# A change to a kernel

A Trainium2 kernel in raw Bass. Each change is traced through the code before it is run; then its result is given, and at the end why.

## The inputs

From the reference program:

~~~python
D_MODEL = 1024
BATCH = 1
SEQ = 1024
DEPTH = 1
CHUNK = 64
Q_BLOCK = 128
HEAD_DIM = 64
DA_HEADS = 4
DA_VDIM = 2 * HEAD_DIM
DA_QK_WIDTH = DA_HEADS * 2 * HEAD_DIM
DA_WIDTH = DA_HEADS * DA_VDIM
SB_HEADS = 8
SB_WIDTH = SB_HEADS * HEAD_DIM
MIX_WIDTH = DA_WIDTH + SB_WIDTH
IN_WIDTH = 2 * DA_QK_WIDTH + DA_WIDTH + 3 * SB_WIDTH
ROPE_THETA = 500000.0
ROPE_DIM = HEAD_DIM // 4
PEER_HEADS = 8
PEER_QDIM = 256
PEER_HALF = PEER_QDIM // 2
N_KEYS = 128
N_EXPERTS = N_KEYS * N_KEYS
PEER_TOPK = 16
PEER_TOKEN_BLOCK = 128
EPS = 1e-6
kernel_name = "hybrid_diffattn_stickbreaking_peer"
_drawn_inputs = setup_inputs
def setup_inputs(seed: int = 0) -> dict:
    key = jax.random.key(seed)
    ks = jax.random.split(key, 12)
    f32 = jnp.float32
    nrm = lambda k, shp, sc: jax.random.normal(k, shp, f32) * sc
    return {
        "x": nrm(ks[0], (BATCH, SEQ, D_MODEL), 1.0),
        "norm1_g": 1.0 + nrm(ks[1], (DEPTH, D_MODEL), 0.02),
        "w_in": nrm(ks[2], (DEPTH, D_MODEL, IN_WIDTH), D_MODEL ** -0.5),
        "da_qk_norm_g": 1.0 + nrm(ks[3], (DEPTH, 2, HEAD_DIM), 0.02),
        "da_lambda": nrm(ks[4], (DEPTH, 4, HEAD_DIM), 0.1),
        "da_subln_g": 1.0 + nrm(ks[5], (DEPTH, DA_VDIM), 0.02),
        "w_out": nrm(ks[6], (DEPTH, MIX_WIDTH, D_MODEL), MIX_WIDTH ** -0.5),
        "norm2_g": 1.0 + nrm(ks[7], (DEPTH, D_MODEL), 0.02),
        "peer_wq": nrm(ks[8], (DEPTH, D_MODEL, PEER_HEADS * PEER_QDIM), D_MODEL ** -0.5),
        "peer_keys": nrm(ks[9], (DEPTH, PEER_HEADS, 2, N_KEYS, PEER_HALF), PEER_HALF ** -0.5),
        "peer_u": nrm(ks[10], (DEPTH, N_EXPERTS, D_MODEL), D_MODEL ** -0.5),
        "peer_v": nrm(ks[11], (DEPTH, N_EXPERTS, D_MODEL), PEER_HEADS ** -0.5),
    }
def setup_inputs(seed=0):
    import zlib
    import numpy as np
    out = dict(_drawn_inputs(seed))
    spreads = {}
    factors = {'da_lambda': 126.824, 'da_subln_g': 2.898, 'norm2_g': 4.259}
    for name, (base, spread) in spreads.items():
        noise = np.random.default_rng([zlib.crc32(name.encode()), seed]).standard_normal(out[name].shape)
        drawn = base * np.exp(spread * noise) if base else spread * noise
        out[name] = __import__('jax').numpy.asarray(drawn.astype(out[name].dtype))
    for name, factor in factors.items():
        out[name] = (out[name] * factor).astype(out[name].dtype)
    return out
~~~

## The kernel

This version passes the check below. Parts that the changes do not touch are left out, as marked.

~~~python
import concourse.bass as bass
from concourse import mybir
from contextlib import ExitStack
F = mybir.dt.float32
R = mybir.dt.float32r
U32 = mybir.dt.uint32
ACT = mybir.ActivationFunctionType
ALU = mybir.AluOpType
AX = mybir.AxisListType
P = 128
T = 1024
D = 1024
C = D // P
TB = T // P
HALF = 512
PEER_HEADS = 8
K = 16
NK = 128
PICKS = PEER_HEADS * K
GB = 2
# ... lines 21 to 23 left out
def project(nc, a_hi, a_lo, ident, iota, neg_half, ident_d, iota_d, cos_d, sin_d, x_d, norm_g_d, w_d, qk_g_d,
            q_hi_d, q_lo_d, k_hi_d, k_lo_d, v_d, mask_raw, mask, unit, lam, sub_g, mask_da_d, mask_sb_d, lam_d, sub_g_d, first_pair, pair_in):
    G = 6
    ITEMS = 8
    HD = 64
    NH = HALF // HD
    ROT = HD // 4 // 2
    with ExitStack() as c:
        def sb(name, shape, dt=F):
            return c.enter_context(nc.sbuf_tensor(name, shape, dt))
        def sem(name):
            return c.enter_context(nc.semaphore(name))
# ... lines 36 to 97 left out
        def _(sp):
# ... lines 99 to 112 left out
            def store(n):
# ... lines 114 to 116 left out
                if what[0] == "v":
                    cols = slice(0, HALF) if what == "va" else slice(HALF, D)
                    sp.dma_start(v_d[k * P:(k + 1) * P, cols], st[:, m % 2]).then_inc(v_out[m % 2], 16)
                    return
                cols = slice((k % 2) * HALF, (k % 2) * HALF + HALF)
                pair = k // 2 + (4 if what[1] == "b" else 0)
                hi_d, lo_d = (q_hi_d, q_lo_d) if what[0] == "q" else (k_hi_d, k_lo_d)
                sp.dma_start(hi_d[pair][:, cols], st_hi[:, m % 2].bitcast(F)).then_inc(qk_out[m % 2], 16)
                sp.wait_ge(st_lo_ok, m + 1)
                sp.dma_start(lo_d[pair][:, cols], st_lo[:, m % 2].bitcast(F)).then_inc(qk_out[m % 2], 16)
# ... lines 127 to 332 left out
                    dve.tensor_tensor(t[0], q1, co, ALU.mult)
                    dve.tensor_tensor(t[1], q2, si, ALU.mult)
                    dve.tensor_tensor(t[2], q2, co, ALU.mult)
                    dve.tensor_tensor(t[3], q1, si, ALU.mult).then_inc(rot_mul, 1)
                    dve.wait_ge(rot_mul, m + 1)
                    dve.tensor_tensor(q1, t[0], t[1], ALU.subtract)
                    dve.tensor_tensor(q2, t[2], t[3], ALU.add).then_inc(rot_ok, 1)
            store_lows(0, 2 * ITEMS)
            dve.tensor_copy(unit[:, :], ident[:, :])
            dve.tensor_copy(mask[:, :, :], mask_raw[:, :, :])
            store_lows(2 * ITEMS, len(stores))
        @block.tensor
        def _(pe):
            def turn_x(tb):
                pe.wait_ge(xs_ok, tb + 1)
                if tb >= 2:
                    pe.wait_ge(lo_ok, tb - 1)
                for ch in range(C):
                    last = pe.transpose(tr_ps[:, tb % 2, ch], x[:, tb % 4, ch * P:(ch + 1) * P], ident[:, :])
                last.then_inc(tr_ok, 1)
            def item(g, k):
                n = ITEMS * g + k
                if 4 <= n < 4 + 2 * ITEMS:
                    pe.wait_ge(copied, n - 3)
                if n >= 4 + 2 * ITEMS:
                    pe.wait_ge(st_ok, stores_until(n - 4))
                    if (n - 4) // ITEMS in (3, 4):
                        pe.wait_ge(st_lo_ok, lows_until("qb" if (n - 4) // ITEMS == 3 else "kb", (n - 4) % ITEMS))
                s = g % 2
                if g in (3, 4):
                    wide = slice((k % 2) * HALF, (k % 2) * HALF + HALF)
                    cols = slice(k // 2 * P, k // 2 * P + P)
                    passes = [(w[:, s, ch, cols], a[:, ch, wide]) for ch in range(C)
                              for w, a in ((w_hi, a_hi), (w_hi, a_lo), (w_lo, a_hi))]
                else:
                    rows = slice(k * P, (k + 1) * P)
                    passes = [(a[:, ch, rows], w[:, s, ch]) for ch in range(C)
                              for a, w in ((a_hi, w_hi), (a_lo, w_hi), (a_hi, w_lo))]
                for m, (l, r) in enumerate(passes):
                    if n == 0 and m % 6 == 0:
                        pe.wait_ge(w_first_lo if m < 12 else w_lo_ok, m // 6 % 2 + 1)
                    last = pe.matmul(pr_ps[:, n % 4], l, r, start=m == 0, stop=m == len(passes) - 1)
                last.then_inc(pr_ok, 1)
            def turn_heads(which, pair):
                pe.wait_ge(rot_ok, 2 * which + 2)
                if pair >= 2:
                    pe.wait_ge(st_lo_ok, lows_until("ka" if which else "qa", 2 * (pair - 2) + 1))
                elif which:
                    pe.wait_ge(st_lo_ok, lows_until("qa", 2 * (pair + 2) + 1))
                for tb in range(TB):
                    last = pe.transpose(tr_ps[:, pair % 2, tb],
                                        qk[:, which, tb, pair * P:(pair + 1) * P], ident[:, :])
                last.then_inc(qt_ok, 1)
            pe.wait_ge(small_in, 32)
            for tb in range(TB):
                turn_x(tb)
                if tb >= 1:
                    pe.wait_ge(lo_ok, tb)
                    item(0, tb - 1)
            for g in range(G):
                if g:
                    pe.wait_ge(w_lo_ok, 4 * g + 2)
                for k in range(ITEMS - 1 if g == 0 else 0, ITEMS):
                    if g == 0:
                        pe.wait_ge(lo_ok, k + 1)
                    item(g, k)
                    if g in (2, 3) and k % 2:
                        turn_heads(g - 2, k // 2)
EXPERT_SIGNALS = (
    "u_in", "u_hi_ok", "u_lo_ok", "q_ok", "top_ok3", "sc_out", "hid_ok", "gate_mm", "gate_ok", "dotted0",
    "late_dotted0", "last_out0", "hid_out0", "pick_ok", "v_in", "a_in0", "g_in", "gated", "v_hi_ok", "v_lo_ok",
    "v_lo_first", "act_hi_ok", "act_lo_ok", "act_lo_first", "x_in3", "small_in3",
    "first_lo_pool", "w_in3", "w_hi_ok3", "w_lo_ok3", "pr_ok3",
    "h_added", "h_out", "ss_ok3", "var_ok3", "rstd_ok3", "xs_ok3", "tr_ok3", "hi_ok3", "lo_ok3", "sc_ok",
# ... lines 407 to 414 stand in the diff
        self.banks = c.enter_context(nc.psum_tensor("banks", [P, 8, HALF], F))
        COLS, J, DENSE = 2, 4, TB - GB
        with ExitStack() as routing:
            def sb(name, shape, dt=F):
                return routing.enter_context(nc.sbuf_tensor(name, shape, dt))
            self.gain = sb("gain3", [P, D])
            self.w_raw = sb("w_raw3", [P, C, HALF])
            self.xs = sb("xs", [P, 2, D])
            self.keysT = sb("keysT", [P, 2 * PEER_HEADS, NK])
            self.w_hi = sb("w_hi3", [P, 2, C, HALF], R)
            self.w_lo = sb("w_lo3", [P, 2, C, HALF], R)
            self.h = sb("h", [P, TB, D])
            self.key_top = self.h[:, 0].rearrange("p (b n k) -> p b n k", b=4, k=K)
            self.key_ix = self.h[:, 1].bitcast(U32).rearrange("p (b n k) -> p b n k", b=4, k=K)
        with ExitStack() as experts:
            def sb(name, shape, dt=F):
                return experts.enter_context(nc.sbuf_tensor(name, shape, dt))
            self.u_raw = sb("u_raw", [P, C, P])
            self.u_hi, self.u_lo = [], []
            for n in range(2):
                self.u_hi.append(sb(f"u_hi{n}", [P, C, P], R))
                self.u_lo.append(sb(f"u_lo{n}", [P, C, P], R))
            self.row_hot = sb("row_hot", [P, 2, 8, NK])
            self.found_odd = sb("found_odd", [P, GB, D])
            self.hid = sb("hid", [P, 2, TD])
            self.row_t = sb("row_t", [P, P])
            self.col_t = sb("col_t", [P, P])
            self.g_t = sb("g_t", [P, P])
            sb("rest_of_row", [P, P])
            self.score = sb("score", [P, 2 * PEER_HEADS, NK])
            self.found = sb("found", [P, GB, D])
            self.stage = sb("stage", [P, 2, NK, 64])
            self.top = sb("top", [P, PEER_HEADS, 2, K])
            self.top_ix = sb("top_ix", [P, PEER_HEADS, 2, K], U32)
            self.top_ixf = sb("top_ixf", [P, PEER_HEADS, 2, K])
            self.pick_part = sb("pick_part", [P, 2, PEER_HEADS, K], U32)
            self.expert = sb("expert", [P, 2, PEER_HEADS, K])
            self.best = sb("best", [P, PEER_HEADS, K])
            self.pick = sb("pick", [P, PEER_HEADS, K], U32)
            self.share = sb("share", [P, PEER_HEADS, K])
            self.pick_u = sb("pick_u", [P, GB, PICKS], U32)
            self.pick_share = sb("pick_share", [P, GB, PICKS])
        with ExitStack() as last:
            def sb(name, shape, dt=F):
                return last.enter_context(nc.sbuf_tensor(name, shape, dt))
            a_hi01 = sb("act_hi01", [P, COLS, TD], R)
            a_lo01 = sb("act_lo01", [P, COLS, TD], R)
            self.acc = sb("acc", [P, DENSE, D])
            found3 = sb("found4_3", [P, GB, D])
            found1 = sb("found4_1", [P, GB, D])
            found0 = sb("found4_0", [P, GB, D])
            self.v_raw = sb("v_raw", [P, COLS, D])
            with ExitStack() as low:
                a_lo00 = low.enter_context(nc.sbuf_tensor("act_lo00", [P, COLS, TD], R))
            self.act_first = sb("act_first", [P, COLS, TD])
            act1 = sb("act_in1", [P, COLS, TD])
            self.gate_in = sb("gate_in", [P, TD // 64, J, 64])
            act0 = sb("act_in0", [P, COLS, TD])
            a_hi1 = sb("act_hi1", [P, J, TD], R)
            a_lo1 = sb("act_lo1", [P, J, TD], R)
            sb("rest_of_stage", [P, 512])
            a_hi00 = sb("act_hi00", [P, COLS, TD], R)
        c.enter_context(nc.sbuf_tensor("room", [P, 33920], F))
        def small(name, shape):
            return c.enter_context(nc.sbuf_tensor(name, shape, F))
        self.tick3 = small("tick3", [P, 4])
        self.ss = small("ss3", [P, TB])
        self.rstd = small("rstd3", [P, TB])
        self.total = small("total", [P, 2, PEER_HEADS])
        self.tick = small("tick", [P, 1])
        self.lag = (6, 11)
        self.late = (7, 12)
        self.act_in = (act0, act1)
        self.a_hi = ((a_hi00[:, :, :], a_hi01[:, :, :]), (a_hi1[:, 0:COLS], a_hi1[:, COLS:J]))
        self.a_lo = ((a_lo00[:, :, :], a_lo01[:, :, :]), (a_lo1[:, 0:COLS], a_lo1[:, COLS:J]))
# ... lines 490 to 499 left out
        self.dotted = [sem("dotted0"), sem("dotted1")]
        self.late_dotted = [sem("late_dotted0"), sem("late_dotted1")]
        self.last_out = [sem("last_out0"), sem("last_out1")]
        self.hid_out = [sem("hid_out0"), sem("hid_out1")]
        self.pick_ok = sem("pick_ok")
        self.v_in = sem("v_in")
        self.a_in = [sem("a_in0"), sem("a_in1")]
# ... lines 507 to 509 left out
        self.v_lo_ok = sem("v_lo_ok")
        self.v_lo_first = sem("v_lo_first")
# ... lines 512 to 514 left out
def route(nc, block, sem, m, a_hi, a_lo, x_first, ident, x_d, w_out_d, norm_g_d, wq_d, keysT_d, h_d, uT_d, score_d):
# ... lines 516 to 520 left out
    rest = xs[:, 1, 0:HALF].rearrange("p (b n) -> p b n", b=4)
# ... lines 522 to 530 left out
    first_lo = [sem("first_lo_pool"), sem("first_lo_dve")]
# ... lines 532 to 554 left out
    def _(sp):
# ... lines 556 to 570 left out
        for tb in range(TB):
            sp.wait_ge(added, TB + tb + 1)
            sp.dma_start(h_d[tb * P:(tb + 1) * P, :], h[:, tb]).then_inc(h_out, 16)
# ... lines 574 to 654 left out
    def _(dve):
# ... lines 656 to 694 left out
        def first_eight(key):
# ... lines 696 to 700 left out
            for b in range(4):
                last = dve.match_replace(rest[:, b], top[:, b, key, 0:8], sc_ps[:, 0, b], LOW)
# ... lines 703 to 705 left out
        def second_eight(key):
            reached(rest_ok, key + 1, 2)
            for b in range(4):
                last = dve.max(top[:, b, key, 8:16], rest[:, b])
            last.then_inc(eight_ok, 1)
            reached(eight_ok, 2 * key + 2, 3)
            for b in range(4):
                last = dve.max_index(top_ix[:, b, key, 8:16], top[:, b, key, 8:16], rest[:, b])
# ... lines 714 to 725 left out
    def _(pe):
        def out_item(g, tb):
# ... lines 728 to 730 left out
            rows = slice(tb * P, (tb + 1) * P)
            passes = [(a[:, ch, rows], w[:, g % 2, ch]) for ch in range(C)
# ... lines 733 to 746 left out
        def query_item(n):
# ... lines 748 to 751 left out
            cols = slice(k // 2 * P, k // 2 * P + P)
            passes = [(w[:, g % 2, ch, cols], a[:, ch, wide]) for ch in range(C)
# ... lines 754 to 786 left out
def hidden(nc, block, sem, m, x_hi, x_lo, x_first, iota, iota16, ident, side_hot, uT_d, u_d, v_d, score_d, hid_d, gate_d,
# ... lines 788 to 793 left out
    PARTS = 4
# ... lines 795 to 803 left out
    LATE = m.late
    COLS = 2
# ... lines 806 to 809 left out
    found = (m.found, m.found_odd)
# ... lines 811 to 831 left out
    stage_out = [sem("stage_out0"), sem("stage_out1")]
# ... lines 833 to 838 left out
    found_in = [[sem("found_in0"), sem("found_odd_in0")], [sem("found_in1"), sem("found_odd_in1")]]
    dotted = m.dotted
    late_in = [sem("late_in0"), sem("late_in1")]
    late_dotted = m.late_dotted
    def ranked_at(tb):
        if isinstance(tb, int) and tb < EARLY:
            return SHORT * tb
        return SHORT * EARLY + RANKS * (tb - EARLY)
    def late(g):
# ... lines 848 to 851 left out
    def _(sp):
        def load_u(j):
            sp.dma_start(u_raw[:, :, :], uT_d[bass.ds(j, 1)].rearrange("o p c i -> p (o c) i"))\
                .then_inc(u_in, 16)
        def load_scores(tb):
            sp.dma_start(score[:, :, :],
                         score_d[bass.ds(tb - EARLY, 1)].rearrange("o t (h n) -> t (o h) n", n=NK))\
                .then_inc(score_in, 16)
        def store_gates(tb, s, n):
            cols = slice(n * NK // PARTS, (n + 1) * NK // PARTS)
            sp.wait_ge(gate_ok, (tb - GB) * SLOTS + s + PER)
            sp.dma_start(gate_d[bass.ds(2 * (tb - GB) + s // PER, 1), :, cols].rearrange("o i j t -> i (o j) t"),
                         stage[:, s // PER, cols]).then_inc(stage_out[s // PER], 16)
        def load_first_rows():
# ... lines 866 to 869 left out
            for x, rows in ((0, m.act_first), (1, m.act_in[1])):
                sp.dma_start(rows[:, :, :], hid_d[COLS * x:COLS * x + COLS].rearrange("j i t -> i j t"))\
                    .then_inc(m.a_in[x], 16)
        def load_first():
            sp.dma_start(m.gate_in[:, 0:EARLY_Q], gate_d[0:EARLY_Q, :, 0:2 * COLS].rearrange("q i j t -> i q j t"))\
                .then_inc(m.g_in, 16)
            sp.dma_start(m.v_raw[:, :, :], v_d[0:COLS].rearrange("j i d -> i j d")).then_inc(m.v_in, 16)
            for g in range(GB):
                sp.wait_ge(late_dotted[g], LATE[g])
            sp.dma_start(m.found4[1][:, :, :], v_d[COLS:2 * COLS].rearrange("j i d -> i j d"))\
                .then_inc(m.v_in, 16)
        def body(tb, phase, ahead, last):
            for s in range(SLOTS):
# ... lines 883 to 892 left out
                sp.dma_start(hid_d[bass.ds(j, 1)].rearrange("o i t -> i (o t)"),
# ... lines 894 to 896 left out
                elif s < PARTS and phase > GB:
# ... lines 898 to 909 left out
    def _(act):
        def exponents(tb):
            act.wait_ge(ranked, ranked_at(tb) + (5 if isinstance(tb, int) and tb < EARLY else 10))
# ... lines 913 to 925 left out
        def high_first():
            for x, rows in ((0, m.act_first), (1, m.act_in[1])):
# ... lines 928 to 931 left out
                act.activation(m.a_hi[0][x][:, :, 0:EARLY_T], rows[:, :, 0:EARLY_T],
                               ACT.Copy).then_inc(m.a_hi_ok, 1)
        def high_first_v():
            act.wait_ge(m.v_in, 32)
            for j in range(2 * COLS):
                act.activation(x_hi[:, j], (m.v_raw if j < COLS else m.found4[1])[:, j % COLS],
# ... lines 938 to 972 left out
        for g in range(GB):
            act.wait_ge(dotted[g], PICKS - LATE[g])
            act.wait_ge(late_dotted[g], LATE[g])
        act.activation(pick_act[:, :, :], pick_act[:, :, :], ACT.Gelu).then_inc(m.pick_ok, 1)
    @block.gpsimd
    def _(pool):
# ... lines 979 to 982 left out
        def gather(g, n):
            if n >= 2:
                pool.wait_ge(dotted[g], n - 1)
            elif n == 0:
                pool.wait_ge(kept, g + 1)
            pool.indirect_dma_start(found[n % 2][:, g], None, u_d,
                                    bass.IndirectOffsetOnAxis(ap=pick_u[:, g, n:n + 1], axis=0))\
                .then_inc(found_in[g][n % 2], 16)
        def gather_late(g, n):
            if n:
                pool.wait_ge(late_dotted[g], n)
            else:
                pool.wait_ge(looked, LOOKS * blocks)
            k = PICKS - LATE[g] + n
            pool.indirect_dma_start(late(g), None, u_d,
                                    bass.IndirectOffsetOnAxis(ap=pick_u[:, g, k:k + 1], axis=0))\
                .then_inc(late_in[g], 16)
        def body(tb, phase, last):
            for s in range(SLOTS):
                j = tb * SLOTS + s
                for g in range(GB):
                    if LAG[g] <= j < LAG[g] + PICKS - LATE[g]:
# ... lines 1005 to 1016 left out
        pool.tensor_tensor(x_lo[:, 2], m.found4[1][:, 0], x_hi[:, 2].bitcast(F),
                           ALU.subtract).then_inc(m.v_lo_ok, 1)
    @block.vector
    def _(dve):
# ... lines 1021 to 1034 left out
        def short(tb):
            return isinstance(tb, int) and tb < EARLY
# ... lines 1037 to 1212 left out
        def dot(g, n):
            dve.wait_ge(found_in[g][n % 2], 16 * (n // 2 + 1))
            dve.scalar_tensor_tensor(out=found[n % 2][:, g], in0=found[n % 2][:, g], scalar=1.0, in1=x_first[:, g],
                                     op0=ALU.mult, op1=ALU.mult,
                                     accum_out=pick_act[:, g, bass.ds(n, 1)]).then_inc(dotted[g], 1)
        def dot_late(g, n):
            k = PICKS - LATE[g] + n
            dve.wait_ge(late_in[g], 16 * (n + 1))
            dve.scalar_tensor_tensor(out=late(g), in0=late(g), scalar=1.0, in1=x_first[:, g],
                                     op0=ALU.mult, op1=ALU.mult,
                                     accum_out=pick_act[:, g, k:k + 1]).then_inc(late_dotted[g], 1)
        def first_lows():
            for j in (0, 1, 3):
                dve.wait_ge(m.v_hi_ok, j + 1)
                dve.tensor_tensor(x_lo[:, j], (m.v_raw if j < COLS else m.found4[1])[:, j % COLS],
                                  x_hi[:, j].bitcast(F), ALU.subtract).then_inc(m.v_lo_first, 1)
        def first_gates():
            for x, rows in ((0, m.act_first), (1, m.act_in[1])):
                dve.wait_ge(m.a_in[x], 16)
                dve.wait_ge(m.g_in, 16)
                a = rows[:, :, 0:EARLY_T].rearrange("p j (q t) -> p j q t", t=STAGE)
                dve.tensor_tensor(a, a, m.gate_in[:, 0:EARLY_Q, COLS * x:COLS * x + COLS]
# ... lines 1235 to 1307 left out
def load_pair(sp, n, buffers, q_hi_d, q_lo_d, k_hi_d, k_lo_d, loaded):
    HD = 64
    q_both, k_hi, k_lo = buffers
    for part in range(2):
        rows = slice(part * HD, part * HD + HD)
        for half, q_d in enumerate((q_hi_d, q_lo_d)):
            here = slice(half * HD, half * HD + HD)
            sp.dma_start(q_both[here, part].bitcast(F), q_d[n][rows]).then_inc(loaded, 16)
            sp.dma_start(k_hi[here, part].bitcast(F), k_hi_d[n][rows]).then_inc(loaded, 16)
            sp.dma_start(k_lo[here, part].bitcast(F), k_lo_d[n][rows]).then_inc(loaded, 16)
def attend(nc, ident, neg_half, mask, unit, lam, sub_g, mix_hi, mix_lo, q_hi_d, q_lo_d, k_hi_d, k_lo_d,
           v_d, first_pair, pair_in, w_first, first_in, w_out_d):
    HEADS_A = 4
    HEADS_B = 8
    HD = 64
# ... lines 1323 to 1335 left out
    with ExitStack() as c:
        def sb(name, shape, dt=F):
            return c.enter_context(nc.sbuf_tensor(name, shape, dt))
        def sem(name):
            return c.enter_context(nc.semaphore(name))
# ... lines 1341 to 1368 left out
        v_in = [sem("v_in_a"), sem("v_in_b")]
# ... lines 1370 to 1411 left out
        def _(sp):
            def load(n):
                load_pair(sp, n, pairs[n % 2], q_hi_d, q_lo_d, k_hi_d, k_lo_d, qk_in[n % 2])
            def load_v(half):
                cols = slice(half * HALF, (half + 1) * HALF)
                sp.dma_start(v[:, :, cols], v_d[:, cols].rearrange("(b p) n -> p b n", p=P)).then_inc(v_in[half], 16)
            load_v(0)
            load(1)
            load_v(1)
# ... lines 1421 to 1440 left out
        def _(act):
# ... lines 1442 to 1507 left out
            def mix_high_b(k):
                h, half = k // 2, k % 2
                rows = slice((h % 2) * HD, (h % 2) * HD + HD)
                act.wait_ge(pvb_ok, pieces_before(units_b, 4 * k + 4))
                act.activation(mix_hi[rows, 4 + h // 2, half * HALF:(half + 1) * HALF], o_half(k)[rows, :],
# ... lines 1513 to 1526 left out
        def _(dve):
# ... lines 1528 to 1608 left out
            def mix_low_b(k):
                h, half = k // 2, k % 2
                rows = slice((h % 2) * HD, (h % 2) * HD + HD)
                s = slice(half * HALF, (half + 1) * HALF)
                dve.wait_ge(hib_ok, k + 1)
                dve.tensor_tensor(mix_lo[rows, 4 + h // 2, s], o_half(k)[rows, :],
                                  mix_hi[rows, 4 + h // 2, s].bitcast(F), ALU.subtract).then_inc(lob_ok, 1)
# ... lines 1616 to 1627 left out
        def _(pe):
# ... lines 1629 to 1682 left out
            for u in range(NA + 3):
# ... lines 1684 to 1688 left out
                if 2 <= u <= NA + 1:
                    pe.wait_ge(w_ok, u - 1)
                    turn(units, u - 2, prob[:, (u - 2) % 3, 0], wT_ok, t_ok)
                if u == NA:
                    pe.wait_ge(p_ok, 2 * NA - 1)
                    scores_b(0)
                    scores_b(1)
                if u == 3:
                    pe.wait_ge(v_in[0], 16)
                if u >= 3:
                    values_a(u - 3)
                for half in range(2):
                    if u >= TB + 5 and (u - 5 - 2 * half) % TB == 0:
                        turn_head((u - 5) // TB - 1, half)
            def values_b(n):
                h, i = units_b[n]
                k = 2 * h + i // 4
                both = slice(HALF + h // 2 * P, HALF + h // 2 * P + P)
                if i % 4 == 0 and k >= 2:
                    pe.wait_ge(lob_ok, k - 1)
                out = o_half(k)[:, (i % 4) * P:(i % 4) * P + P]
                for m, blocks in enumerate(pieces(i)):
                    at = pieces_before(units_b, n) + m
                    pe.wait_ge(wTb_ok, at + 1)
                    for j, b in enumerate(blocks):
                        last = pe.matmul(out, v[:, b, both], wT[:, at % 4, j],
                                         start=b == 0, stop=b == i)
                    last.then_inc(pvb_ok, 1)
            pe.wait_ge(wT_ok, ALL_A)
            pe.wait_ge(v_in[1], 16)
            for n in range(1, NB + 2):
                if 3 <= n + 1 < NB:
                    scores_b(n + 1)
                if 1 <= n <= NB:
                    pe.wait_ge(a_ok, n)
                    turn(units_b, n - 1, take[:, TAKE[(n - 1) % 3]], wTb_ok, tb_ok)
                if n == 2:
                    pe.wait_ge(o_ok, NA)
                if n == 6:
                    pe.wait_ge(lo_ok, 2 * HEADS_A)
                if n >= 2:
                    values_b(n - 2)
                if n in (3, 5):
                    turn_head(HEADS_A - 1, n // 2 - 1)
def weigh(nc, block, sem, m, v_hi, v_lo, v_d, hid_d, gate_d, h_d, pick_v, pick_act, out_d):
    J = 4
    HALVES = 2
    STAGE = 64
    GROUPS = NK // J
    TURNS = GROUPS // 2
    COLS = J // HALVES
    DENSE = TB - GB
    PICK = PICKS // GROUPS
    BANKS = 2
    EARLY_Q = TD // STAGE - 1
    EARLY_T = EARLY_Q * STAGE
    acc, v_raw, act_in, gate_in, a_hi, a_lo = m.acc, m.v_raw, m.act_in, m.gate_in, m.a_hi, m.a_lo
    found = m.found4
    part = m.banks[:, 0:4].rearrange("p (s h) n -> p s (h n)", h=2)
    first_sum = m.banks[:, 4:8].rearrange("p (b h) n -> p b (h n)", h=2)
    h_in = sem("h_in")
    v_in = m.v_in
    a_in = m.a_in
    g_in = m.g_in
    gated = m.gated
    v_hi_ok = m.v_hi_ok
    v_lo_ok = m.v_lo_ok
    a_hi_ok = m.a_hi_ok
    a_lo_ok = m.a_lo_ok
    part_ok = sem("part_ok")
    added = sem("acc_added")
    seeded = sem("seeded")
    found_in = [sem(f"found4_in{n}") for n in range(PICK)]
# ... lines 1762 to 1780 stand in the diff
            elif x:
                sp.wait_ge(a_lo_ok, 1 + HALVES)
            else:
                sp.wait_ge(gated, 2 * HALVES)
                sp.wait_ge(m.last_out[0], 16)
            sp.dma_start(act_in[x][:, :, :], hid_d[bass.ds(J * g + COLS * x, COLS)].rearrange("j i t -> i j t"))\
                .then_inc(a_in[x], 16)
        def load_gates(g):
            sp.wait_ge(gated, HALVES * (g + 1))
            sp.dma_start(gate_in[:, :, :, :], gate_d[:, :, bass.ds(J * g, J), :].rearrange("q i j t -> i q j t"))\
                .then_inc(g_in, 16)
        def store_last(n):
            cols = slice(n * NK // 4, (n + 1) * NK // 4)
            sp.dma_start(gate_d[TD // STAGE - 1, :, cols], m.stage[:, 1, cols]).then_inc(m.last_out[n > 0], 16)
        def load_rest(n):
            if n == 0:
                sp.wait_ge(gated, HALVES * (GROUPS + 1))
            elif n == 3:
# ... lines 1799 to 1805 stand in the diff
        load_v(1, 0)
        for s in range(2):
            sp.wait_ge(m.hid_out[s], 16 * ALL_STEPS // 2)
        load_act(1, 1)
# ... lines 1810 to 1820 stand in the diff
        load_gates(3)
        load_v(3, 0)
        load_act(3, 1)
        with sp.Fori(1, TURNS - 1) as p:
            for s in range(2):
                g = 2 * p + s
                load_v(g + 1, 1)
                load_act(g + 2, 0)
                load_gates(g + 2)
                load_v(g + 2, 0)
                load_act(g + 2, 1)
        load_v(GROUPS - 1, 1)
        for n in range(DENSE):
            load_rest(n)
        for n in range(DENSE):
            if n == DENSE - 1:
                for b in range(GB):
                    sp.wait_ge(copied, DENSE + b + 1)
                    sp.dma_start(out_d[b * P:(b + 1) * P, :], found[0][:, b]).then_inc(out_ok, 16)
            sp.wait_ge(added, DENSE * (GROUPS - 1) + n + 1)
            sp.dma_start(out_d[(GB + n) * P:(GB + n + 1) * P, :], acc[:, n]).then_inc(out_ok, 16)
        sp.wait_ge(out_ok, 16 * TB)
    @block.scalar
# ... lines 1844 to 1856 stand in the diff
        for x, rows in ((0, m.act_first), (1, act_in[1])):
            act.wait_ge(gated, HALVES + x + 1)
            act.activation(a_hi[0][x][:, :, EARLY_T:], rows[:, :, EARLY_T:], ACT.Copy).then_inc(a_hi_ok, 1)
        high(1, 1)
        with act.Fori(1, TURNS) as p:
            high(2 * p, 0)
            high(2 * p + 1, 1)
    @block.gpsimd
    def _(pool):
        def gather(k):
            for b in range(GB):
# ... lines 1868 to 1873 stand in the diff
                    pool.wait_ge(v_lo_ok, 1)
                else:
                    for g in range(GB):
                        pool.wait_ge(m.dotted[g], PICKS - m.late[g])
                        pool.wait_ge(m.late_dotted[g], m.late[g])
                pool.indirect_dma_start(found[k % PICK][:, b], None, v_d.rearrange("j i d -> (j i) d"),
                                        bass.IndirectOffsetOnAxis(ap=pick_v[:, b, k:k + 1], axis=0))\
                    .then_inc(found_in[k % PICK], 16)
        def gathers(g, place):
            if g == 1:
                if place:
                    gather(place - 1)
            elif g == 2:
                gather(3 + place)
            elif g <= PICK + 2:
                gather(7 + 5 * (g - 3) + place)
                if place == 3:
                    gather(7 + 5 * (g - 3) + 4)
            else:
                gather(PICK * g - 1 + place)
        for x, rows in ((0, m.act_first), (1, act_in[1])):
            pool.wait_ge(a_hi_ok, HALVES + x + 1)
            pool.tensor_tensor(a_lo[0][x][:, :, EARLY_T:], rows[:, :, EARLY_T:],
                               a_hi[0][x][:, :, EARLY_T:].bitcast(F), ALU.subtract).then_inc(a_lo_ok, 1)
        for g in range(1, GROUPS):
            s = g % 2
            for x in range(HALVES):
# ... lines 1901 to 1907 stand in the diff
                pool.tensor_tensor(a_lo[s][x], act_in[x][:, :, :], a_hi[s][x].bitcast(F),
                                   ALU.subtract).then_inc(a_lo_ok, 1)
                gathers(g, 2 * x + 1)
        gather(PICKS - 1)
    @block.vector
    def _(dve):
        def gates(g, x):
            dve.wait_ge(a_in[x], 16 * (g + 1))
            dve.wait_ge(g_in, 16 * (g + 1))
            a = act_in[x][:, :, :].rearrange("p j (q t) -> p j q t", t=STAGE)
            dve.tensor_tensor(a, a, gate_in[:, :, COLS * x:COLS * x + COLS].rearrange("p q j t -> p j q t"),
                              ALU.mult).then_inc(gated, 1)
        def last_gates(x):
            rows = act_in[1] if x else m.act_first
            dve.wait_ge(m.gate_ok, DENSE * 16)
            a = rows[:, :, EARLY_T:]
            dve.tensor_tensor(a, a, m.stage[:, 1, COLS * x:COLS * x + COLS], ALU.mult).then_inc(gated, 1)
        def add(g, n):
            dve.wait_ge(part_ok, DENSE * g + n + 1)
            if isinstance(g, int) and g == 0:
                dve.tensor_copy(acc[:, n], part[:, n % BANKS]).then_inc(added, 1)
                return
            if isinstance(g, int) and g == GROUPS - 1:
                dve.wait_ge(copied, n + 1)
            dve.tensor_tensor(acc[:, n], acc[:, n], part[:, n % BANKS], ALU.add).then_inc(added, 1)
        def pick(k, n, turn):
            dve.wait_ge(found_in[n], 16 * GB * (turn + 1))
            for b in range(GB):
                if not (isinstance(k, int) and k == 0):
                    dve.wait_ge(picked[b], k)
                dve.scalar_tensor_tensor(out=first_sum[:, b], in0=found[n][:, b],
                                         scalar=pick_act[:, b, bass.ds(k, 1)], in1=first_sum[:, b],
                                         op0=ALU.mult, op1=ALU.add).then_inc(picked[b], 1)
        def add_pick(g, n):
            pick(PICK * g + n, n, g)
        def group(g, left):
            add(g, 0)
            add_pick(g, 0)
            add(g, 1)
            if left >= 1:
                gates(g + 1, 1)
            add(g, 2)
            add_pick(g, 1)
            add(g, 3)
            add_pick(g, 2)
            add(g, 4)
            if left >= 2:
                gates(g + 2, 0)
            add(g, 5)
            add_pick(g, 3)
        def group_of(count, g, first):
            def next_pick(n):
                if n < count:
                    pick(first + n, (first + n) % PICK, (first + n) // PICK)
            add(g, 0)
            next_pick(0)
            add(g, 1)
            gates(g + 1, 1)
            add(g, 2)
            next_pick(1)
            add(g, 3)
            next_pick(2)
            add(g, 4)
            gates(g + 2, 0)
            next_pick(3)
            add(g, 5)
            next_pick(4)
        add(0, 0)
        for x in range(HALVES):
            last_gates(x)
        add(0, 1)
        dve.wait_ge(m.pick_ok, 1)
        dve.tensor_tensor(pick_act[:, :, :], pick_act[:, :, :], m.pick_share[:, :, :], ALU.mult).then_inc(seeded, 1)
        add(0, 2)
        gates(1, 0)
        add(0, 3)
# ... lines 1984 to 1990 stand in the diff
        group_of(PICK, 1, 0)
        for g in range(2, PICK + 2):
            group_of(PICK + 1, g, PICK + (PICK + 1) * (g - 2))
        with dve.Fori(PICK // 2 + 1, TURNS - 1) as p:
            group(2 * p, 2)
# ... lines 1996 to 2002 stand in the diff
        for n in range(DENSE):
            add(GROUPS - 1, n)
            if n + 1 < DENSE:
                add_rest(n + 1)
            if n < PICK:
                add_pick(GROUPS - 1, n)
            elif n == PICK:
                for b in range(GB):
                    dve.wait_ge(picked[b], PICKS)
                    dve.tensor_copy(found[0][:, b], first_sum[:, b]).then_inc(copied, 1)
    @block.tensor
    def _(pe):
        def group(g, s):
            for n in range(DENSE):
                pe.wait_ge(added, DENSE * g + n - BANKS + 1)
                rows = slice(n * P, (n + 1) * P)
                for j in range(J):
                    if n == 0 and j % COLS == 0:
                        pe.wait_ge(v_lo_ok, HALVES * g + j // COLS)
                        pe.wait_ge(a_lo_ok, HALVES * (g + 1) + j // COLS)
                    h, l = a_hi[s][j // COLS][:, j % COLS, rows], a_lo[s][j // COLS][:, j % COLS, rows]
                    vh, vl = v_hi[:, J * s + j], v_lo[:, J * s + j]
                    for k, (a, v) in enumerate(((h, vh), (h, vl), (l, vh))):
                        for y in range(2):
                            cols = slice(y * HALF, (y + 1) * HALF)
                            last = pe.matmul(part[:, n % BANKS, cols], a, v[:, cols],
                                             start=j == 0 and k == 0, stop=j == J - 1 and k == 2)
                last.then_inc(part_ok, 1)
        def group_first():
            for n in range(DENSE):
                if n < BANKS:
                    pe.wait_ge(m.hid_ok, ALL_STEPS - 1 + n)
                else:
                    pe.wait_ge(added, n - BANKS + 1)
                if n == DENSE - 1:
                    pe.wait_ge(a_lo_ok, 1 + HALVES)
                rows = slice(n * P, (n + 1) * P)
                for j in range(J):
                    x = j // COLS
                    if n == 0:
                        pe.wait_ge(v_hi_ok, j + 1)
                        pe.wait_ge(m.a_lo_first if x else a_lo_ok, 1)
                    h, l = a_hi[0][x][:, j % COLS, rows], a_lo[0][x][:, j % COLS, rows]
                    for k, (a, v) in enumerate(((h, v_hi[:, j]), (l, v_hi[:, j]), (h, v_lo[:, j]))):
                        if n == 0 and k == 2:
                            pe.wait_ge(v_lo_ok if j == 2 else m.v_lo_first, (1, 2, 1, 3)[j])
                        for y in range(2):
                            cols = slice(y * HALF, (y + 1) * HALF)
                            last = pe.matmul(part[:, n % BANKS, cols], a, v[:, cols],
                                             start=j == 0 and k == 0, stop=j == J - 1 and k == 2)
                last.then_inc(part_ok, 1)
        group_first()
        group(1, 1)
        with pe.Fori(1, TURNS) as p:
            group(2 * p, 0)
            group(2 * p + 1, 1)
def layer(nc, x, norm1_g, w_in, qk_norm_g, lam, subln_g, w_out, norm2_g, wq, keysT, uT, u, v, ident_d, iota_d,
          mask_da_d, mask_sb_d, cos_d, sin_d, out):
    def dram(name, shape):
        return nc.dram_tensor(name, shape, F, kind="Internal").ap()
    q_hi_d = dram("q_hi_d", [8, P, T])
    q_lo_d = dram("q_lo_d", [8, P, T])
    k_hi_d = dram("k_hi_d", [8, P, T])
    k_lo_d = dram("k_lo_d", [8, P, T])
    val_d = dram("val_d", [T, D])
    h_d = dram("h_d", [T, D])
    score_d = dram("score_d", [TB // 2, P, 2 * PEER_HEADS * NK])
    hid_d = dram("hid_d", [NK, P, TD])
    gate_d = dram("gate_d", [TD // 64, P, NK, 64])
    with ExitStack() as outer:
        pick_v = outer.enter_context(nc.sbuf_tensor("pick_v", [P, GB, PICKS], U32))
        pick_act = outer.enter_context(nc.sbuf_tensor("pick_act", [P, GB, PICKS], F))
        with ExitStack() as c:
            def sb(name, shape, dt=F):
# ... lines 2077 to 2107 left out
            def sem(name):
                return signals[name]
# ... lines 2110 to 2112 left out
            with nc.Block() as block:
                route(nc, block, sem, m, side_hi, side_lo, x_first, ident, x, w_out, norm2_g, wq, keysT, h_d, uT,
# ... lines 2115 to 2117 left out
                weigh(nc, block, sem, m, side_hi, side_lo, v, hid_d, gate_d, h_d, pick_v, pick_act, out)
# ... lines 2119 to 2160 left out
~~~

## The check

Each version is built for the chip and then run in the instruction-level simulator with its race detector on. The run must end, and the outputs must be finite and agree with the reference within bounds. A version can fail by a data race, a semaphore race, a deadlock, NaN or inf, wrong values, a read of memory that it has not written, or a refusal by the build. The simulator fills memory that was never written with NaN and refuses most reads of bytes that still belong to an earlier tile.

## Change 1, to the kernel above

~~~diff
--- before.py
+++ after.py
@@ -407,8 +407,8 @@
     "eight_ok", "rest_ok3", "sc_sb", "score_in", "hid_mm", "hot_ok", "col_ok", "table_ok", "stage_out0",
     "ranked", "looked", "exped", "turned", "tables", "kept", "found_in0", "late_in0", "h_in", "part_ok",
     "acc_added", "seeded", "found4_in0", "found4_in1", "found4_in2", "found4_in3", "picked0", "first_copied",
-    "out_ok", "acc_in0", "dotted1", "late_dotted1", "last_out1", "hid_out1", "a_in1", "first_lo_dve",
-    "stage_out1", "found_in1", "found_odd_in0", "found_odd_in1", "late_in1", "picked1", "acc_in1",
+    "out_ok", "rest_in", "dotted1", "late_dotted1", "last_out1", "hid_out1", "a_in1", "first_lo_dve",
+    "stage_out1", "found_in1", "found_odd_in0", "found_odd_in1", "late_in1", "picked1", "v_far_in",
 )
 class Shared:
     def __init__(self, nc, c, sem):
@@ -1762,19 +1762,24 @@
     picked = [sem("picked0"), sem("picked1")]
     copied = sem("first_copied")
     out_ok = sem("out_ok")
-    acc_in = [sem("acc_in0"), sem("acc_in1")]
+    rest_in = sem("rest_in")
+    v_far_in = sem("v_far_in")
     ALL_STEPS = TB * 16
     rest = [m.gate_in.rearrange("p q j t -> p (q j t)")[:, n * D:(n + 1) * D] for n in range(3)]
     rest += [v_raw[:, n] for n in range(COLS)] + [act_in[0].rearrange("p j t -> p (j t)")[:, 0:D]]
     @block.sync
     def _(sp):
         def load_v(g, x):
-            if isinstance(g, int) and g == 1 and x == 0:
-                sp.wait_ge(m.v_lo_first, COLS)
+            if isinstance(g, int) and g == 1:
+                if x == 0:
+                    sp.wait_ge(m.v_lo_first, COLS)
+            elif isinstance(g, int) and g == 2 and x == 0:
+                sp.wait_ge(v_lo_ok, HALVES)
             else:
                 sp.wait_ge(v_lo_ok, HALVES * (g - 1) + x + 1)
-            sp.dma_start(v_raw[:, :, :], v_d[bass.ds(J * g + COLS * x, COLS)].rearrange("j i d -> i j d"))\
-                .then_inc(v_in, 16)
+            rows = found[3] if isinstance(g, int) and g == 1 and x else v_raw
+            sp.dma_start(rows[:, :, :], v_d[bass.ds(J * g + COLS * x, COLS)].rearrange("j i d -> i j d"))\
+                .then_inc(v_far_in if isinstance(g, int) and g == 1 and x else v_in, 16)
         def load_act(g, x):
             if not (isinstance(g, int) and g == 1):
                 sp.wait_ge(a_lo_ok, HALVES * g + x)
@@ -1799,7 +1804,7 @@
                 sp.wait_ge(v_lo_ok, HALVES * GROUPS - 1)
             elif n == 5:
                 sp.wait_ge(a_lo_ok, HALVES * GROUPS)
-            sp.dma_start(rest[n], h_d[(GB + n) * P:(GB + n + 1) * P]).then_inc(acc_in[n >= 3], 16)
+            sp.dma_start(rest[n], h_d[(GB + n) * P:(GB + n + 1) * P]).then_inc(rest_in, 16)
         sp.wait_ge(m.gate_ok, DENSE * 16)
         for n in range(4):
             store_last(n)
@@ -1810,11 +1815,14 @@
         load_act(1, 0)
         load_gates(1)
         load_v(1, 1)
-        sp.dma_start(found[3][:, :, :], h_d[0:GB * P].rearrange("(b p) d -> p b d", p=P)).then_inc(h_in, 16)
+        for g in range(GB):
+            sp.wait_ge(m.dotted[g], PICKS - m.late[g])
+            sp.wait_ge(m.late_dotted[g], m.late[g])
+        sp.dma_start(found[2][:, :, :], h_d[0:GB * P].rearrange("(b p) d -> p b d", p=P)).then_inc(h_in, 16)
         sp.wait_ge(m.last_out[1], 48)
+        load_v(2, 0)
         load_act(2, 0)
         load_gates(2)
-        load_v(2, 0)
         load_act(2, 1)
         load_v(2, 1)
         load_act(3, 0)
@@ -1844,13 +1852,19 @@
     def _(act):
         def high(g, s):
             for x in range(HALVES):
-                act.wait_ge(v_in, 16 * (HALVES * g + x + 1))
+                if isinstance(g, int) and g == 1 and x:
+                    act.wait_ge(v_far_in, 16)
+                elif isinstance(g, int) and g == 1:
+                    act.wait_ge(v_in, 16 * (HALVES * g + x + 1))
+                else:
+                    act.wait_ge(v_in, 16 * (HALVES * g + x))
                 if isinstance(g, int) and g == 1:
                     act.wait_ge(m.last_out[0], 16)
                     act.wait_ge(m.last_out[1], 48)
                 else:
                     act.wait_ge(part_ok, DENSE * (g - 1))
-                act.activation(v_hi[:, J * s + COLS * x:J * s + COLS * x + COLS], v_raw[:, :, :],
+                rows = found[3] if isinstance(g, int) and g == 1 and x else v_raw
+                act.activation(v_hi[:, J * s + COLS * x:J * s + COLS * x + COLS], rows[:, :, :],
                                ACT.Copy).then_inc(v_hi_ok, 1)
                 act.wait_ge(gated, HALVES * (g + 1) + x + 1)
                 act.activation(a_hi[s][x], act_in[x][:, :, :], ACT.Copy).then_inc(a_hi_ok, 1)
@@ -1868,6 +1882,8 @@
                 if k >= PICK:
                     pool.wait_ge(picked[b], k - PICK + 1)
                 elif k == PICK - 1:
+                    pool.wait_ge(v_lo_ok, HALVES + 1)
+                elif k == 2:
                     pool.wait_ge(seeded, 2)
                 elif k == 1:
                     pool.wait_ge(m.v_lo_first, J - 1)
@@ -1901,7 +1917,8 @@
                 q = HALVES * g + x
                 pool.wait_ge(v_hi_ok, q + HALVES + 1)
                 cols = slice(J * s + COLS * x, J * s + COLS * x + COLS)
-                pool.tensor_tensor(v_lo[:, cols], v_raw[:, :, :], v_hi[:, cols].bitcast(F),
+                rows = found[3] if g == 1 and x else v_raw
+                pool.tensor_tensor(v_lo[:, cols], rows[:, :, :], v_hi[:, cols].bitcast(F),
                                    ALU.subtract).then_inc(v_lo_ok, 1)
                 gathers(g, 2 * x)
                 pool.wait_ge(a_hi_ok, q + HALVES + 1)
@@ -1984,7 +2001,7 @@
         gates(1, 1)
         add(0, 4)
         dve.wait_ge(h_in, 16)
-        dve.tensor_copy(first_sum[:, :, :], found[3][:, :, :]).then_inc(seeded, 1)
+        dve.tensor_copy(first_sum[:, :, :], found[2][:, :, :]).then_inc(seeded, 1)
         add(0, 5)
         gates(2, 0)
         dve.wait_ge(seeded, 2)
@@ -1996,7 +2013,7 @@
             group(2 * p + 1, 2)
         group(GROUPS - 2, 1)
         def add_rest(n):
-            dve.wait_ge(acc_in[n >= 3], 16 * 3)
+            dve.wait_ge(rest_in, 16 * DENSE)
             dve.wait_ge(added, DENSE * (GROUPS - 2) + n + 1)
             dve.tensor_tensor(acc[:, n], acc[:, n], rest[n], ALU.add).then_inc(copied, 1)
         add_rest(0)
~~~

### Trace

1. Hunks in order.
- EXPERT_SIGNALS: `acc_in0` becomes `rest_in`, `acc_in1` becomes `v_far_in`; the count of names stays the same.
- weigh: the `acc_in` pair becomes those two semaphores.
- `load_v`: (1,1) goes to `found[3]` on `v_far_in` with no wait of its own; (2,0) waits `v_lo_ok >= 2`.
- `load_rest`: all six loads count on `rest_in`.
- sync prologue: h rows go to `found[2]` after waits on `dotted` and `late_dotted`; `load_v(2, 0)` moves ahead of `load_act(2, 0)`.
- `high`: new `v_in` counts, and source `found[3]` for (1,1).
- `gather`: k=3 waits `v_lo_ok >= 3`, k=2 waits `seeded >= 2`.
- Pool low part: source `found[3]` for (1,1).
- Vector: the seed copy reads `found[2]`.
- `add_rest`: waits `rest_in >= 96`.

2. Names. Both new semaphores are requested through `sem(...)` and both stand in the tuple. No printed line still asks for `acc_in`. How `signals` is built is left out, but the positions and total are preserved.

3. `v_in` values. `load_first` gives 16 and 32, `load_v(1,0)` gives 48, `load_v(2,0)` 64, `load_v(2,1)` 80. Act waits 48 for (1,0), `v_far_in` 16 for (1,1), then `16 * (HALVES * g + x)`: 64 for (2,0), 80 for (2,1), 16*20 for (10,0), 16*63 for (31,1). Total loads on `v_in` are 2 + 1 + 60 = 63. The counts agree.

4. Can two loads in flight meet one `v_in` wait? The Trainium skill's DMA page warns that increments of overlapping DMAs on one semaphore can fill an earlier wait. `load_v(2,0)` waits `v_lo_ok >= 2`. `v_lo_ok` is 1 from `x_lo[:, 2]` and 2 from pool (1,0), which waits `v_hi_ok >= 5`: four first-group highs, then act (1,0), which itself passed `v_in >= 48`. So load (1,0) is complete before load (2,0) starts. `load_v(2,1)` waits 4, which is pool (2,0); `load_v(3,0)` waits 5, pool (2,1). There is one load in flight each time. `v_far_in` has one producer.

5. `v_raw` reuse. Its readers before load (2,0) are act (1,0) and pool (1,0), both behind `v_lo_ok >= 2`; (1,1) no longer reads it. The lower threshold is therefore the matching one.

6. What lies under `found[3]`? In bytes in the `last` layout: 6144 + 6144 + 24576 = 36864, so `found4_3` is 36864..45056. In `experts`: `u_raw` and four halves 20480, `row_hot` to 28672, `found_odd` to 36864, `hid` (2*768*4) to 43008, four rows of 512 to 45056. So load (1,1) overwrites `hid`, `row_t`, `col_t` and `g_t`. It lost its `v_lo_ok >= 2` wait; is anything still reading there?
Before it, sync has passed `m.hid_out[s] >= 16 * 64` for both s, so every hid store has finished reading. It also passed `m.gate_ok >= 96`, and `load_gates(1)` waits `gated >= 4`, issued by vector after all its hidden-phase work. The exact row-table readers are left out, but the gate results depend on them. `late(g)` is also left out; the late waits before loading `found4[1]` suggest the score region at 45056..53248, outside this buffer. No overlap is shown.

7. Readers of the new data in `found[3]`. Act (1,1) waits `v_far_in >= 16`. Pool (1,1) waits `v_hi_ok >= 6`, which is that act instruction. Shapes are [P,2,D] on both sides, as with `v_raw`, and Pool touches only SBUF. The (1,1) targets `v_hi[:, 6:8]` and `v_lo[:, 6:8]` may now be written earlier than before, but each still follows (1,0) on the same strict FIFO queue and the `last_out` waits.

8. Gather 3 next overwrites `found[3]`. It runs at g=2 place 0. `v_lo_ok` 3 is pool (1,1), and that followed act's read. Both readers are covered by `v_lo_ok >= HALVES + 1`.

9. `found[2]`: its definition is in lines left out. The old gather 2 wrote it behind `dotted` and `late_dotted`, which fits a buffer read by the dots. The h load now sits behind exactly these waits for both g. Other readers cannot be seen. The seed copy waits `h_in >= 16`; gather 2 waits `seeded >= 2`. The two `seeded` increments are the `pick_act` product and that copy, both on vector in order, so 2 means the copy ended. Its output is fp32 in PSUM banks 4..7, unchanged.

10. Could gather 2 on `seeded` lock up? `gathers(1, place)` issues gather 0, 1, 2 at places 1, 2, 3, so gather 2 follows `a_lo(1,1)`. The copy needs `add(0,4)` and `h_in`. `add(0,4)` needs only the first group's matmuls; `gates(1,0)` and `gates(1,1)` before it need `load_act(1,·)` and `load_gates(1)`, all issued before the h load. `h_in` needs the dots, which precede weigh's vector work. No edge returns to gather 2.

11. Sync order after the h load: `last_out[1] >= 48`, then load (2,0) on pool (1,0). Pool (1,0) needs act (1,0), which needs `v_in` 48. `load_act(2,0)` needs `a_lo_ok >= 4`, pool (1,0), behind `gated` 5. `load_gates(2)` needs `gated >= 6`, `gates(1,1)`. `load_act(2,1)` needs `a_lo_ok >= 5`, which comes before gather 2. `load_v(2,1)` needs pool (2,0), after gather 2, hence after the seed copy, which needs nothing from later sync entries. `gates(2,0)` follows the copy and is fed by `load_act(2,0)`. In group 1, pick 3 needs gather 3, issued right after `v_lo(2,0)`. It advances.

12. Does the merged rest wait close a cycle at the tail? `add_rest(0)` now needs all six loads before `add(31, 0)`. Loads 3 and 4 need `v_lo_ok >= 63`, pool (31,1); load 5 needs `a_lo_ok >= 64`, pool (31,0), since (g,x) gives 2g+2+x. Pool (31,1) comes after gathers 123 and 124, which need `picked` 120 and 121. Those are picks 119 and 120, the latter in `group(30, 1)`, before `add_rest(0)`. Act for g=31 needs `part_ok >= 180`, groups 0..29. Its `gates(31,0)` came in `group(29, 2)` and `gates(31,1)` in `group(30, 1)`. `load_v(31,1)` needs `v_lo_ok >= 62`, pool (31,0). Nothing needs `add(31, ·)`, so no cycle. Six DMAs with a wait for the full 96 leave no partial count.

13. Middle trip, p=5: `load_v(11,1)` waits `v_lo_ok >= 2*10+2 = 22`, pool (11,0), since (g,x) gives 2g+x. `load_v(12,0)` waits 23, pool (11,1). The loop is consistent with single-buffered `v_raw`.

14. Weighing. Every changed count closes and both long wait chains end. The riskiest access is the unguarded-looking `load_v(1, 1)` into `found[3]`, closed by `sp.wait_ge(m.hid_out[s], 16 * ALL_STEPS // 2)` with `sp.wait_ge(m.gate_ok, DENSE * 16)`. The next is the h load into `found[2]`, closed by the dotted waits as far as printed. The forecast is a pass, with residual doubt over the left-out owner of `found[2]`.

Verdict before the run: it passes the check (chance of passing: 84 in 100).

### Result

The version passed the check. It also gave the right result on a Trainium2 chip.

## Why change 1 passed

A near version failed with a semaphore race:

~~~text
SemaphoreRace: Activation (I-21872) waits for semaphore $187 v_in >= 48, which can be met by SP (I-21692) (incremented it to 48) and also by SP (I-21702) (incremented it to 64): on hardware the wait may pass after either.
~~~

From that version to this one:

~~~diff
--- before.py
+++ after.py
@@ -408,6 +408,6 @@
     "ranked", "looked", "exped", "turned", "tables", "kept", "found_in0", "late_in0", "h_in", "part_ok",
     "acc_added", "seeded", "found4_in0", "found4_in1", "found4_in2", "found4_in3", "picked0", "first_copied",
-    "out_ok", "acc_in0", "dotted1", "late_dotted1", "last_out1", "hid_out1", "a_in1", "first_lo_dve",
-    "stage_out1", "found_in1", "found_odd_in0", "found_odd_in1", "late_in1", "picked1", "acc_in1",
+    "out_ok", "rest_in", "dotted1", "late_dotted1", "last_out1", "hid_out1", "a_in1", "first_lo_dve",
+    "stage_out1", "found_in1", "found_odd_in0", "found_odd_in1", "late_in1", "picked1", "v_far_in",
 )
 class Shared:
@@ -1763,5 +1763,6 @@
     copied = sem("first_copied")
     out_ok = sem("out_ok")
-    acc_in = [sem("acc_in0"), sem("acc_in1")]
+    rest_in = sem("rest_in")
+    v_far_in = sem("v_far_in")
     ALL_STEPS = TB * 16
     rest = [m.gate_in.rearrange("p q j t -> p (q j t)")[:, n * D:(n + 1) * D] for n in range(3)]
@@ -1779,5 +1780,5 @@
             rows = found[3] if isinstance(g, int) and g == 1 and x else v_raw
             sp.dma_start(rows[:, :, :], v_d[bass.ds(J * g + COLS * x, COLS)].rearrange("j i d -> i j d"))\
-                .then_inc(v_in, 16)
+                .then_inc(v_far_in if isinstance(g, int) and g == 1 and x else v_in, 16)
         def load_act(g, x):
             if not (isinstance(g, int) and g == 1):
@@ -1804,5 +1805,5 @@
             elif n == 5:
                 sp.wait_ge(a_lo_ok, HALVES * GROUPS)
-            sp.dma_start(rest[n], h_d[(GB + n) * P:(GB + n + 1) * P]).then_inc(acc_in[n >= 3], 16)
+            sp.dma_start(rest[n], h_d[(GB + n) * P:(GB + n + 1) * P]).then_inc(rest_in, 16)
         sp.wait_ge(m.gate_ok, DENSE * 16)
         for n in range(4):
@@ -1852,5 +1853,10 @@
         def high(g, s):
             for x in range(HALVES):
-                act.wait_ge(v_in, 16 * (HALVES * g + x + 1))
+                if isinstance(g, int) and g == 1 and x:
+                    act.wait_ge(v_far_in, 16)
+                elif isinstance(g, int) and g == 1:
+                    act.wait_ge(v_in, 16 * (HALVES * g + x + 1))
+                else:
+                    act.wait_ge(v_in, 16 * (HALVES * g + x))
                 if isinstance(g, int) and g == 1:
                     act.wait_ge(m.last_out[0], 16)
@@ -2008,5 +2014,5 @@
         group(GROUPS - 2, 1)
         def add_rest(n):
-            dve.wait_ge(acc_in[n >= 3], 16 * 3)
+            dve.wait_ge(rest_in, 16 * DENSE)
             dve.wait_ge(added, DENSE * (GROUPS - 2) + n + 1)
             dve.tensor_tensor(acc[:, n], acc[:, n], rest[n], ALU.add).then_inc(copied, 1)
~~~

The easiest place to break is `load_v(1, 1)`. It now goes to `found[3]` and has no `v_lo_ok` wait, so it can be in flight together with `load_v(1, 0)`, which raises `v_in` from 32 to 48.

In the near version both loads counted on `v_in`. The message names Activation's wait for `v_in >= 48`, met by the load that reaches 48 or by the one that reaches 64. The rule comes from the message and from the Trainium skill's DMA page. Engines finish independently, so a second load's early increments can fill the count while the first load's data is still missing.

Here the line `.then_inc(v_far_in if isinstance(g, int) and g == 1 and x else v_in, 16)` gives the far load its own semaphore, and `act.wait_ge(v_far_in, 16)` reads it. Later waits drop by one load: `16 * (HALVES * g + x)` is 64 for (2,0) and 1008 for (31,1), matching 2 + 1 + 60 = 63 loads.

On `v_in`, `load_v(2, 0)` waits `v_lo_ok` 2. That follows Pool's (1,0) subtraction, and so Activation's completed wait for 48.

Merging the `acc_in` pair into `rest_in` frees one name, which `v_far_in` takes, so the list keeps its length. It is safe because every `add_rest` waits for 16 * 6 = 96, the total of all six loads.

The trace in hindsight. The forecast was right. Steps 3 and 4 decided it: `v_far_in` has one producer, and each load left on `v_in` after the first two, which one wait for 32 counts together, starts only after the previous one was waited for. Step 14 ranks the buffer reuse in `found[3]` first, while the near run failed on the shared count.

Step 12 is false where it says "Nothing needs `add(31, ·)`". The output stores wait for `DENSE * (GROUPS - 1) + n + 1`, and from its third block on the tensor engine's group 31 waits for `added` counts that `add(31, ·)` raises. What holds is that none of the six rest loads needs it, so there is still no cycle.

Steps 6 and 9 rested partly on left-out lines, the readers of the row tables and the definition of `found[2]`. The result settles both for this check, and the chip run gave the right result.

To carry over. When a load is moved to its own buffer and its wait is dropped, check whether it can be in flight with the previous load on the same semaphore. If so, and a wait counts the previous load without it, either give it its own semaphore, as here, and recompute every later cumulative count, or let the wait take the total of both loads, or start the load only after the previous one was waited for.
